# A change to a kernel

A Trainium2 kernel in Tile for eight cores. Each change is traced through the code before it is run; then its result is given, and at the end why.

## The reference

~~~python
import math
import jax, jax.numpy as jnp
from jax import lax
import numpy as np
D_MODEL = 2048
BATCH = 1
SEQ = 1024
DEPTH = 1
CHUNK = 64
HEAD_DIM = 64
N_HEADS = 16
N_KV_HEADS = 2
GROUP = N_HEADS // N_KV_HEADS
ATTN_WIDTH = N_HEADS * HEAD_DIM
KV_WIDTH = N_KV_HEADS * HEAD_DIM
WINDOW = 128
WINDOW_CHUNKS = WINDOW // CHUNK
BAND = WINDOW_CHUNKS * CHUNK
N_BUCKETS = 32
MAX_DISTANCE = 128
CONV_WIDTH = D_MODEL // 2
CONV_K = 3
D_MIX = ATTN_WIDTH + CONV_WIDTH
SPLIT_SIZES = (ATTN_WIDTH, KV_WIDTH, KV_WIDTH, ATTN_WIDTH,
               CONV_WIDTH, CONV_WIDTH, CONV_WIDTH, CONV_WIDTH)
SPLIT_POINTS = tuple(int(s) for s in np.cumsum(SPLIT_SIZES)[:-1])
IN_COLS = int(sum(SPLIT_SIZES))
EPS = 1e-6
NEG = -1e30
kernel_name = "hymba_swa_sink_shortconv_t5bias"
def rmsnorm(x, w):
    xf = x.astype(jnp.float32)
    y = xf * lax.rsqrt(jnp.mean(xf * xf, axis=-1, keepdims=True) + EPS)
    return (y * w.astype(jnp.float32)).astype(x.dtype)
def t5_bucket(rel):
    n = -rel
    half = N_BUCKETS // 2
    ret = (n < 0).astype(np.int32) * half
    n = np.abs(n)
    max_exact = half // 2
    nf = np.maximum(n, 1).astype(np.float32)
    large = max_exact + (np.log(nf / max_exact) / math.log(MAX_DISTANCE / max_exact)
                         * (half - max_exact)).astype(np.int32)
    large = np.minimum(large, half - 1)
    return ret + np.where(n < max_exact, n, large).astype(np.int32)
def band_bias(rel_bias):
    i = np.arange(CHUNK)[:, None]
    j = np.arange(BAND)[None, :]
    rel = j - (WINDOW_CHUNKS - 1) * CHUNK - i
    bucket = jnp.asarray(t5_bucket(rel))
    b = jnp.take(rel_bias.astype(jnp.float32), bucket, axis=0)
    return jnp.transpose(b, (2, 0, 1)).reshape(N_KV_HEADS, GROUP, CHUNK, BAND)
def make_band(t):
    parts = []
    for s in reversed(range(WINDOW_CHUNKS)):
        if s == 0:
            parts.append(t)
        else:
            pad = [(0, 0)] * t.ndim
            pad[1] = (s, 0)
            parts.append(jnp.pad(t, pad)[:, :-s])
    return jnp.concatenate(parts, axis=2)
def swa_sink_attention(q, k, v, sinks, rel_bias):
    b_, s_, _ = q.shape
    nc = s_ // CHUNK
    q = q.reshape(b_, nc, CHUNK, N_KV_HEADS, GROUP, HEAD_DIM)
    kb = make_band(k.reshape(b_, nc, CHUNK, N_KV_HEADS, HEAD_DIM))
    vb = make_band(v.reshape(b_, nc, CHUNK, N_KV_HEADS, HEAD_DIM))
    logits = jnp.einsum('bnqkgd,bnskd->bnkgqs', q, kb).astype(jnp.float32)
    logits = logits * (1.0 / math.sqrt(HEAD_DIM)) + band_bias(rel_bias)[None, None]
    key_back = (WINDOW_CHUNKS - 1) - jnp.arange(BAND) // CHUNK
    valid = jnp.arange(nc)[:, None] >= key_back[None, :]
    logits = jnp.where(valid[None, :, None, None, None, :], logits, NEG)
    sink = sinks.astype(jnp.float32).reshape(1, 1, N_KV_HEADS, GROUP, 1, 1)
    m = jnp.maximum(jnp.max(logits, axis=-1, keepdims=True), sink)
    p = jnp.exp(logits - m)
    denom = jnp.sum(p, axis=-1, keepdims=True) + jnp.exp(sink - m)
    p = (p / denom).astype(vb.dtype)
    o = jnp.einsum('bnkgqs,bnskd->bnqkgd', p, vb)
    return o.reshape(b_, s_, ATTN_WIDTH)
def short_gated_conv(h, c_gate, b_gate, conv_w, conv_b):
    u = c_gate * h
    up = jnp.pad(u, ((0, 0), (CONV_K - 1, 0), (0, 0)))
    s_ = u.shape[1]
    y = conv_b
    for t in range(CONV_K):
        y = y + conv_w[t] * up[:, t:t + s_]
    return b_gate * y
def setup_float32(seed: int = 0) -> dict:
    key = jax.random.key(0)
    ks = jax.random.split(key, 9)
    f32 = jnp.float32
    x = jax.random.normal(ks[0], (BATCH, SEQ, D_MODEL), f32)
    norm_w = 1.0 + 0.02 * jax.random.normal(ks[1], (DEPTH, D_MODEL), f32)
    w_in = jax.random.normal(ks[2], (DEPTH, D_MODEL, IN_COLS), f32) * D_MODEL ** -0.5
    sinks = jax.random.normal(ks[3], (DEPTH, N_HEADS), f32)
    conv_w = jax.random.normal(ks[4], (DEPTH, CONV_K, CONV_WIDTH), f32) * CONV_K ** -0.5
    conv_b = 0.01 * jax.random.normal(ks[5], (DEPTH, CONV_WIDTH), f32)
    w_out = jax.random.normal(ks[6], (DEPTH, D_MIX, D_MODEL), f32) * D_MIX ** -0.5
    rel_bias = 0.5 * jax.random.normal(ks[7], (N_BUCKETS, N_HEADS), f32)
    final_norm_w = 1.0 + 0.02 * jax.random.normal(ks[8], (D_MODEL,), f32)
    return {"x": x, "norm_w": norm_w, "w_in": w_in, "sinks": sinks,
            "conv_w": conv_w, "conv_b": conv_b, "w_out": w_out,
            "rel_bias": rel_bias, "final_norm_w": final_norm_w}
def reference_float32(x, norm_w, w_in, sinks, conv_w, conv_b, w_out, rel_bias, final_norm_w):
    for l in range(DEPTH):
        hn = rmsnorm(x, norm_w[l])
        proj = jnp.einsum('bsd,de->bse', hn, w_in[l])
        q, k, v, g_attn, h, c_gate, b_gate, g_conv = jnp.split(proj, SPLIT_POINTS, axis=-1)
        attn = swa_sink_attention(q, k, v, sinks[l], rel_bias)
        conv = short_gated_conv(h, c_gate, b_gate, conv_w[l], conv_b[l])
        mixed = jnp.concatenate([attn * jax.nn.silu(g_attn),
                                 conv * jax.nn.silu(g_conv)], axis=-1)
        x = x + jnp.einsum('bse,ed->bsd', mixed, w_out[l])
    return rmsnorm(x, final_norm_w)
_drawn_inputs = setup_float32
def setup_float32(seed=0):
    import zlib
    import numpy as np
    out = dict(_drawn_inputs(seed))
    spreads = {}
    factors = {'norm_w': 3.449, 'sinks': 64.0, 'conv_b': 61.587, 'final_norm_w': 8.186, 'rel_bias': 5.706}
    for name, (base, spread) in spreads.items():
        noise = np.random.default_rng([zlib.crc32(name.encode()), seed]).standard_normal(out[name].shape)
        drawn = base * np.exp(spread * noise) if base else spread * noise
        out[name] = __import__('jax').numpy.asarray(drawn.astype(out[name].dtype))
    for name, factor in factors.items():
        out[name] = (out[name] * factor).astype(out[name].dtype)
    return out
def setup_inputs():
    return {k: jnp.asarray(v).astype(jnp.bfloat16) for k, v in setup_float32(0).items()}
def reference(**inputs):
    out = reference_float32(**{k: v.astype(jnp.float32) for k, v in inputs.items()})
    return jax.tree.map(lambda v: v.astype(jnp.bfloat16), out)
~~~

## The kernel

This version passes the check below.

~~~python
import math
import numpy as np
import concourse.bass as bass
import concourse.tile as tile
from concourse import mybir
from concourse.masks import make_identity
from concourse.libnrt import PhysicalAddress, get_dma_mask_from_physical, logical_to_physical_core_id
from concourse.kernels.custom_comms.operand import DstId, remote_transfer
BF = mybir.dt.bfloat16
F32 = mybir.dt.float32
ALU = mybir.AluOpType
ACTF = mybir.ActivationFunctionType
AX = mybir.AxisListType
D = 2048
KT = 16
HALO = 64
TOK = 512
EPS = 1e-6
NEG8 = -8e30
def input_shard_spec():
    q = ("core_b", "hbm")
    return {
        "w_out": (None, None, q),
        "sinks": (None, q),
        "conv_w": (None, None, q),
        "conv_b": (None, q),
        "rel_bias": (None, q),
        "final_norm_w": (q,),
    }
def _onehot():
    rel = np.arange(192) - 127
    n = -rel
    half, me = 16, 8
    ret = (n < 0).astype(np.int32) * half
    n = np.abs(n)
    nf = np.maximum(n, 1).astype(np.float32)
    large = me + (np.log(nf / me) / math.log(128 / me) * (half - me)).astype(np.int32)
    large = np.minimum(large, half - 1)
    b = ret + np.where(n < me, n, large).astype(np.int32)
    e = np.zeros((32, 192), np.float32)
    e[b, np.arange(192)] = 8.0
    return e
HALF_GROUP = 4
ENGINES = 16
def _routes(parity):
    phys = [logical_to_physical_core_id(lg, parity, trn_type="TRN2") for lg in range(128)]
    table = {}
    for lg, ps in enumerate(phys):
        chip = lg - lg % 8
        rank = lg % 8
        first = chip + rank - rank % 4
        taken, group = 0, []
        for r in range(first, first + 4):
            pd = phys[r]
            free = get_dma_mask_from_physical(ps, pd) & ~taken
            eng = [e for e in range(ENGINES) if free >> e & 1][:4]
            assert len(eng) == 4
            m = sum(1 << e for e in eng)
            taken |= m
            group.append((pd, m))
        root = phys[chip]
        table[ps] = (rank, group, (root, get_dma_mask_from_physical(ps, root)))
    return table
def kernel(tc, ins, outs):
    nc = tc.nc
    x, w_in = ins["x"], ins["w_in"]
    out = outs[0]
    ET = mybir.EngineType
    routes = [_routes(0), _routes(1)]
    with (
        tc.sbuf_pool(name="sb", bufs=1) as sb,
        tc.sbuf_pool(name="wk", bufs=2) as wk,
        tc.psum_pool(name="ps", bufs=1) as ps,
        tc.tile_pool(name="dr", bufs=1, space=bass.MemoryType.DRAM) as dr,
        tc.manual_schedule(engines={ET.PE, ET.SP, ET.DVE, ET.Activation, ET.Pool}),
    ):
        warm = sb.tile([128, 512], BF, name="warm")
        nc.vector.memset(warm[:], 0.0)
        wps = ps.tile([128, 512], F32, tag="b7", name="wps")
        for _ in range(6):
            nc.tensor.matmul(wps[:], warm[:, 0:128], warm[:], start=True, stop=True)
        tabs = sb.tile([128, 2], F32, name="tabs")
        nc.vector.memset(tabs[:], 1.0)
        params = sb.tile([24, 128], BF, name="params")
        nc.scalar.dma_start(out=params[0:16, :], in_=ins["norm_w"][0].rearrange("(a b) -> a b", a=16))
        nc.scalar.dma_start(out=params[16:22, :], in_=ins["conv_w"][0].rearrange("t (a b) -> (t a) b", a=2))
        nc.scalar.dma_start(out=params[22:24, :], in_=ins["conv_b"][0].rearrange("(a b) -> a b", a=2))
        ident = sb.tile([128, 128], BF, name="ident")
        make_identity(nc, ident[:])
        pid_sp = nc.sync.partition_id()
        half_sp, cq_sp = pid_sp // 4, pid_sp % 4
        pid_g = nc.gpsimd.partition_id()
        cq_g = pid_g % 4
        pid_v = nc.vector.partition_id()
        half_v, cq_v = pid_v // 4, pid_v % 4
        xT = sb.tile([128, KT, HALO + TOK], BF, name="xT")
        Wkv = sb.tile([128, KT, 256], BF, tag="wA", name="Wkv")
        Wq = sb.tile([128, KT, 256], BF, tag="wB", name="Wq")
        Wg = sb.tile([128, KT, 2, 256], BF, tag="wC", name="Wg")
        Wc = sb.tile([128, KT, 3, 256], BF, name="Wc")
        wv = w_in[0].rearrange("(k p) c -> p k c", p=128)
        w5 = w_in[0][:, 1280:6400].rearrange("(k p) (s c) -> p k s c", p=128, s=5)
        csl = bass.ds(cq_sp * 256, 256)
        cslg = bass.ds(cq_g * 256, 256)
        ks = [(0, 1), (1, 2), (2, 4), (4, 8), (8, 12), (12, 16)]
        def load_x(k0, k1):
            nc.sync.dma_start_transpose(
                out=xT[:, k0:k1, HALO:], in_=x[0][bass.ds(half_sp * 512, 512), 128 * k0 : 128 * k1]
            )
        def load_kv(eng, k0, k1):
            eng.dma_start(out=Wkv[:, k0:k1, :], in_=wv[:, k0:k1, 1024:1280])
        load_kv(nc.scalar, 0, 2)
        nc.scalar.activation(tabs[:, 1:2], tabs[:, 0:1], ACTF.Silu)
        load_kv(nc.scalar, 2, 4)
        relb = sb.tile([32, 4], BF, name="relb")
        nc.scalar.dma_start(out=relb[:], in_=ins["rel_bias"][:, :])
        eh = nc.inline_tensor(_onehot(), name="t5_onehot")
        eh_sb = sb.tile([32, 192], F32, name="eh_sb")
        nc.scalar.dma_start(out=eh_sb[:], in_=eh[:, :])
        sink = sb.tile([128, 2], BF, name="sink")
        def load_g(eng, k0, k1, cs):
            if k1 - k0 == 1:
                eng.dma_start(out=Wg[:, k0, :, :], in_=w5[:, k0, 0:5:4, cs])
            else:
                for s in range(2):
                    eng.dma_start(out=Wg[:, k0:k1, s, :], in_=w5[:, k0:k1, 4 * s, cs])
        for k0, k1 in ks[:3]:
            load_g(nc.gpsimd, k0, k1, cslg)
        identf = sb.tile([128, 128], F32, name="identf")
        make_identity(nc, identf[:])
        for h in range(2):
            src = ins["sinks"][0].rearrange("(p h) -> h p", h=2)[h : h + 1, :]
            nc.gpsimd.dma_start(out=sink[64 * h : 64 * h + 64, :], in_=src.to_broadcast([64, 2]))
        ones = sb.tile([128, 2], F32, name="ones")
        nc.vector.memset(ones[:], 1.0)
        mhalf = sb.tile([128, 8], F32, name="mhalf")
        nc.vector.memset(mhalf[:], -0.5)
        epsb = sb.tile([128, 1], F32, name="epsb")
        nc.vector.memset(epsb[:], EPS)
        flags = sb.tile([128, 4], F32, name="flags")
        nc.vector.memset(flags[:, 0:1], 0.0)
        nc.vector.memset(flags[:, 1:2], 1.0)
        nc.vector.memset(flags[:, 2:3], NEG8)
        nc.vector.memset(flags[:, 3:4], 0.0)
        keep = sb.tile([128, 1], F32, name="keep")
        nc.vector.tensor_copy(keep[:], flags[:, bass.ds(half_v, 1)])
        negm = sb.tile([128, 1], F32, name="negm")
        nc.vector.tensor_copy(negm[:], flags[:, bass.ds(half_v + 2, 1)])
        pT_ps = ps.tile([128, 24], BF, tag="b7", name="pT_ps")
        nc.tensor.transpose(pT_ps[:], params[:], ident[0:24, 0:24])
        pT = sb.tile([128, 24], F32, name="pT")
        nc.vector.tensor_copy(pT[:], pT_ps[:])
        wps2 = ps.tile([128, 512], F32, tag="b6", name="wps2")
        for _ in range(2):
            nc.tensor.matmul(wps2[:], warm[:, 0:128], warm[:], start=True, stop=True)
        def load_group(k0, k1):
            load_x(k0, k1)
            nc.sync.dma_start(out=Wq[:, k0:k1, :], in_=wv[:, k0:k1, csl])
            if k0 >= 4:
                load_kv(nc.sync, k0, k1)
                load_g(nc.sync, k0, k1, csl)
        for k0, k1 in ks[:4]:
            load_group(k0, k1)
        relf = sb.tile([32, 4], F32, name="relf")
        t_sb = sb.tile([4, 192], BF, name="t_sb")
        xs0 = sb.tile([128, 2, HALO + TOK], BF, name="xs0")
        xs = [xs0[:, k] if k < 2 else xT[:, k] for k in range(KT)]
        acc = sb.tile([128, HALO + TOK], F32, name="acc")
        acc2 = sb.tile([128, TOK], F32, name="acc2")
        wkv = sb.tile([128, KT, 2, 64], BF, name="wkv")
        P1 = [ps.tile([128, TOK], F32, tag=f"b{i}", name=f"p1_{i}") for i in range(7)]
        def lhs1(i, k):
            if i == 0:
                return wkv[:, k, :, :].rearrange("p a b -> p (a b)")
            j = (i - 1) % 2
            if i < 3:
                return Wq[:, k, 128 * j : 128 * j + 128]
            return Wg[:, k, (i - 3) // 2, 128 * j : 128 * j + 128]
        def mm1(i, k):
            nc.tensor.matmul(P1[i][:], lhs1(i, k), xs[k][:, HALO:], start=(k == 0), stop=(k == KT - 1))
        sqs = {}
        def square(k):
            sq = wk.tile([128, TOK], F32, tag=f"w{k % 2}", name="sq")
            nc.scalar.activation(sq[:], xT[:, k, HALO:], ACTF.Square)
            sqs[k] = sq
        def scale(k):
            nc.vector.tensor_scalar(xs[k][:, HALO:], xT[:, k, HALO:], pT[:, k : k + 1], None, op0=ALU.mult)
        def accum(k):
            eng, a = (nc.vector, acc[:, HALO:]) if k % 2 == 0 else (nc.gpsimd, acc2[:])
            if k < 2:
                eng.tensor_copy(a, sqs[k][:])
            else:
                eng.tensor_add(a, a, sqs[k][:])
        def halo():
            sqh = sb.tile([128, KT, HALO], F32, name="sqh")
            nc.scalar.activation(sqh[:], xT[:, :, 0:HALO], ACTF.Square)
            nc.vector.tensor_tensor(
                xs0[:, :, 0:HALO], xT[:, 0:2, 0:HALO], pT[:, 0:2].unsqueeze(2).to_broadcast([128, 2, HALO]), op=ALU.mult
            )
            nc.vector.tensor_tensor(
                xT[:, 2:, 0:HALO], xT[:, 2:, 0:HALO], pT[:, 2:KT].unsqueeze(2).to_broadcast([128, KT - 2, HALO]), op=ALU.mult
            )
            nc.vector.tensor_reduce(acc[:, 0:HALO], sqh[:].rearrange("p k t -> p t k"), axis=AX.X, op=ALU.add)
        scr = dr.tile([4, 64, 192], BF, name="scr")
        bias = sb.tile([128, 2, 2, 128], BF, name="bias")
        def pick_kv(k0, k1):
            nc.vector.tensor_copy(
                wkv[:, k0:k1, :, :],
                Wkv[:, k0:k1, :].rearrange("p k (s h c) -> p k s h c", s=2, h=2)[:, :, :, bass.ds(cq_v // 2, 1), :].rearrange("p k s o c -> p k s (o c)"),
            )
        for k0, k1 in [(0, 2)] + ks[2:]:
            if k0 == 4:
                load_group(8, 12)
                nc.sync.dma_start_transpose(out=xT[:, :, 0:HALO], in_=x[0][bass.ds(half_sp * 448, 64), :])
                nc.sync.dma_start(out=scr[:], in_=t_sb[:].unsqueeze(1).to_broadcast([4, 64, 192]))
                load_group(12, 16)
                sf = scr[:].rearrange("h i u -> h (i u)")
                for p in range(2):
                    for h in range(2):
                        src = sf[2 * p + h : 2 * p + h + 1, 63 : 63 + 64 * 191].rearrange("o (i u) -> (o i) u", u=191)[:, 0:128]
                        nc.sync.dma_start(out=bias[64 * h : 64 * h + 64, 0, p, :], in_=src)
            if k0 == 12:
                halo()
            for k in range(k0, k1):
                square(k)
                scale(k)
                if k == k0:
                    pick_kv(k0, k1)
                if k >= 2:
                    accum(k - 2)
                if k < 12:
                    for i in (1, 2, 3, 4, 5, 6, 0):
                        mm1(i, k)
                if k == 3:
                    nc.vector.tensor_copy(relf[:], relb[:])
                    t_ps = ps.tile([4, 192], F32, tag="b7", name="t_ps")
                    nc.tensor.matmul(t_ps[:], relf[:], eh_sb[:], start=True, stop=True)
                    nc.vector.tensor_copy(t_sb[:], t_ps[:])
        accum(KT - 2)
        accum(KT - 1)
        nc.vector.tensor_add(acc[:, HALO:], acc[:, HALO:], acc2[:])
        def load_c(s, k0, k1):
            nc.sync.dma_start(out=Wc[:, k0:k1, s, :], in_=w5[:, k0:k1, 1 + s, csl])
        for s in range(3):
            for k0, k1 in ((0, 8), (8, 16)):
                load_c(s, k0, k1)
        wo = sb.tile([128, KT, 512], BF, name="wo")
        nc.sync.dma_start(out=wo[:], in_=ins["w_out"][0].rearrange("(k p) c -> p k c", p=128))
        xres = sb.tile([128, 4, 512], BF, name="xres")
        nc.sync.dma_start(
            out=xres[:],
            in_=x[0][bass.ds(half_sp * 512, 512), bass.ds(cq_sp * 512, 512)].rearrange("(t p) c -> p t c", p=128),
        )
        fw = sb.tile([128, 512], BF, name="fw")
        nc.sync.dma_start(out=fw[:], in_=ins["final_norm_w"].rearrange("(a b) -> a b", a=1).to_broadcast([128, 512]))
        for i in (0, 1):
            for k in range(12, KT):
                mm1(i, k)
        st = ps.tile([128, 8], F32, tag="b7", name="st")
        blk = [HALO, HALO + 128, HALO + 256, HALO + 384, 0]
        for j, b in enumerate(blk):
            nc.tensor.matmul(st[:, j : j + 1], acc[:, b : b + 128], ones[:, 0:1], start=True, stop=True, skip_group_check=True)
        r = sb.tile([128, 5], F32, name="r")
        nc.vector.tensor_scalar(r[:], st[:, 0:5], 1.0 / D, EPS, op0=ALU.mult, op1=ALU.add)
        nc.gpsimd.tensor_tensor(r[:], r[:], mhalf[:, 0:5], op=ALU.pow)
        bias0 = sb.tile([128, 2, 2, 128], BF, name="bias0")
        nc.vector.tensor_copy(bias[:, 1, :, :], bias[:, 0, :, :])
        nc.vector.tensor_copy(bias0[:], bias[:])
        nc.vector.tensor_scalar(bias0[:, 0, :, 0:64], bias[:, 0, :, 0:64], negm[:], None, op0=ALU.add)
        sinkf = sb.tile([128, 2], F32, name="sinkf")
        nc.vector.tensor_copy(sinkf[:], sink[:])
        for k in range(12, KT):
            mm1(2, k)
        RB = sb.tile([128, HALO + TOK], F32, name="RB")
        RBp = ps.tile([128, TOK], F32, tag="b7", name="RBp")
        for j in range(4):
            nc.tensor.matmul(RBp[:, 128 * j : 128 * j + 128], r[:, j : j + 1].to_broadcast([128, 128]), identf[:], start=True, stop=True, skip_group_check=True)
        nc.scalar.copy(RB[:, HALO:], RBp[:])
        for k in range(12, KT):
            mm1(3, k)
        hb = ps.tile([128, 2, HALO], F32, tag="b7", name="hb")
        nc.tensor.matmul(hb[:, 0, :], r[:, 4:5].to_broadcast([128, 128]), identf[:, 0:HALO], start=True, stop=True, skip_group_check=True)
        for k in range(KT):
            nc.tensor.matmul(hb[:, 1, :], lhs1(0, k), xs[k][:, 0:HALO], start=(k == 0), stop=(k == KT - 1), skip_group_check=True)
        nc.scalar.copy(RB[:, 0:HALO], hb[:, 0, :])
        for i in (4, 5, 6):
            for k in range(12, KT):
                mm1(i, k)
        kvT = sb.tile([128, HALO + TOK], BF, name="kvT")
        kT2 = sb.tile([128, HALO + TOK], BF, name="kT2")
        nc.vector.tensor_mul(kvT[:, HALO:], P1[0][:], RB[:, HALO:])
        qT = []
        for p in range(2):
            t = sb.tile([128, TOK], BF, name=f"qT{p}")
            nc.vector.tensor_mul(t[:], P1[1 + p][:], RB[:, HALO:])
            qT.append(t)
        nc.vector.tensor_mul(kvT[:, 0:HALO], hb[:, 1, :], RB[:, 0:HALO])
        nc.scalar.copy(kT2[64:128, :], kvT[0:64, :])
        sg = [sb.tile([128, TOK], BF, name=f"sg{i}") for i in range(4)]
        def silu(i):
            gs = wk.tile([128, TOK], F32, tag=f"gs{i % 2}", name="gs")
            nc.vector.tensor_mul(gs[:], P1[3 + i][:], RB[:, HALO:])
            nc.scalar.activation(sg[i][:], gs[:], ACTF.Silu)
        RB2 = sb.tile([128, HALO + TOK], F32, name="RB2")
        nc.gpsimd.tensor_mul(RB2[:], RB[:], RB[:])
        gv = Wg[:].rearrange("p (t r a) s c -> p t r (a s c)", t=2, r=8)
        yv = [
            Wkv[:].rearrange("p (r a) c -> p r (a c)", r=8),
            Wq[:].rearrange("p (r a) c -> p r (a c)", r=8),
            gv[:, 0],
            gv[:, 1],
        ]
        yss = sb.tile([128, 4, 8, 2], BF, name="yss")
        nc.gpsimd.memset(yss[:], 0.0)
        ysend = sb.tile([128, 4, 512], BF, name="ysend")
        ssend = sb.tile([128, 4, 2], BF, name="ssend")
        v_sb = sb.tile([128, 8, 64], BF, name="v_sb")
        PT = sb.tile([128, 16, 128], BF, name="PT")
        sst = {}
        def scores(s, bank):
            S = ps.tile([128, 2, 2, 128], F32, tag=bank, name="S")
            bt = bias0 if s == 0 else bias
            nc.tensor.matmul(S[:], ident[:], bt[:], start=True, stop=False, skip_group_check=True)
            for c in range(2):
                n = 2 * s + c
                for p in range(2):
                    for h in range(2):
                        r_ = slice(64 * h, 64 * h + 64)
                        kt = kvT if h == 0 else kT2
                        nc.tensor.matmul(
                            S[r_, c, p, :], qT[p][r_, 64 * n : 64 * n + 64], kt[r_, 64 * n : 64 * n + 128],
                            start=False, stop=True, skip_group_check=True,
                        )
            sst[s] = S
        def smax(s):
            S = sst[s]
            mx = wk.tile([128, 2, 2], F32, name="mx")
            nc.vector.tensor_reduce(mx[:], S[:], axis=AX.X, op=ALU.max)
            mm = wk.tile([128, 2, 2], F32, name="mm")
            nc.vector.scalar_tensor_tensor(
                mm[:], mx[:], 0.125, sinkf[:].unsqueeze(1).to_broadcast([128, 2, 2]), op0=ALU.mult, op1=ALU.max
            )
            nm = wk.tile([128, 2, 2], F32, name="nm")
            nc.vector.tensor_scalar(nm[:], mm[:], -1.0, None, op0=ALU.mult)
            sd = wk.tile([128, 2, 2], F32, name="sd")
            nc.vector.tensor_tensor(sd[:], sinkf[:].unsqueeze(1).to_broadcast([128, 2, 2]), mm[:], op=ALU.subtract)
            es = sb.tile([128, 2, 2], F32, name=f"es{s}")
            den = sb.tile([128, 2, 2], F32, name=f"den{s}")
            E = wk.tile([128, 2, 2, 128], F32, tag=f"w{s % 2}", name="E")
            for c in range(2):
                for p in range(2):
                    nc.scalar.activation(
                        E[:, c, p, :], S[:, c, p, :], ACTF.Exp, scale=0.125,
                        bias=nm[:, c, p : p + 1], accum_out=den[:, c, p : p + 1],
                    )
            nc.scalar.activation(es[:], sd[:], ACTF.Exp)
            sst[s] = (E, den, es)
        def snorm(s):
            E, den, es = sst[s]
            nc.vector.tensor_add(den[:], den[:], es[:])
            nc.vector.reciprocal(den[:], den[:])
            Pn = wk.tile([128, 2, 2, 128], BF, name="Pn")
            nc.gpsimd.tensor_tensor(Pn[:], E[:], den[:].unsqueeze(3).to_broadcast([128, 2, 2, 128]), op=ALU.mult)
            sst[s] = Pn
        def transp(s, bank):
            pt_ps = ps.tile([128, 4, 128], BF, tag=bank, name="pt_ps")
            for i in range(4):
                nc.tensor.transpose(pt_ps[:, i, :], sst[s][:, i // 2, i % 2, :], ident[:])
            nc.scalar.copy(PT[:, 4 * s : 4 * s + 4, :], pt_ps[:])
        m_at = [sb.tile([128, 2, 256], BF, name=f"m_at{t}") for t in range(2)]
        m_cA = sb.tile([128, 2, 256], BF, name="m_cA")
        m_cB = [sb.tile([128, 256], BF, name=f"m_cB{j}") for j in range(2)]
        r_at = [sb.tile([128, 4, 2, 256], BF, name=f"r_at{t}") for t in range(2)]
        r_cA = sb.tile([128, 4, 2, 256], BF, name="r_cA")
        r_cB = [sb.tile([128, 4, 256], BF, name=f"r_cB{j}") for j in range(2)]
        def values(t, bank):
            O = ps.tile([128, 2, 256], F32, tag=bank, name=f"O{t}")
            for n in range(4 * t, 4 * t + 4):
                for p in range(2):
                    for h in range(2):
                        nc.tensor.matmul(
                            O[64 * h : 64 * h + 64, p, 64 * n - 256 * t : 64 * n - 256 * t + 64], v_sb[:, n, :], PT[:, 2 * n + p, 64 * h : 64 * h + 64],
                            start=True, stop=True, skip_group_check=True,
                        )
            for p in range(2):
                nc.vector.tensor_mul(m_at[t][:, p, :], O[:, p, :], sg[p][:, 256 * t : 256 * t + 256])
        u = [sb.tile([128, 2 + TOK], F32, name=f"u{j}") for j in range(2)]
        class Conv:
            def __init__(self, part, j, dst):
                self.part, self.j, self.dst = part, j, dst
                self.t0 = HALO + 256 * part
                self.lo = self.t0 - 2 if part == 0 else self.t0
                self.nt = 258 if part == 0 else 256
            def mm(self, i):
                a, n = (self.t0, 256) if i == 2 else (self.lo, self.nt)
                t = ps.tile([128, 258], F32, tag=f"b{3 + i}", name="cps")
                for k in range(KT):
                    nc.tensor.matmul(t[:, 0:n], Wc[:, k, i, 128 * self.j : 128 * self.j + 128], xs[k][:, a : a + n], start=(k == 0), stop=(k == KT - 1))
                return t
            def h(self):
                hp = self.mm(0)
                self.hs = wk.tile([128, 258], F32, name="hs")
                nc.vector.tensor_mul(self.hs[:, 0 : self.nt], hp[:, 0 : self.nt], RB2[:, self.lo : self.lo + self.nt])
            def zpre(self):
                self.z = sb.tile([128, 256], F32, name=f"z{self.part}{self.j}")
                b0 = 256 * self.part
                nc.gpsimd.tensor_mul(self.z[:], RB[:, self.t0 : self.t0 + 256], sg[2 + self.j][:, b0 : b0 + 256])
            def c(self):
                j, b0 = self.j, 256 * self.part
                cp = self.mm(1)
                o = self.lo - HALO + 2
                nc.vector.tensor_mul(u[j][:, o : o + self.nt], self.hs[:, 0 : self.nt], cp[:, 0 : self.nt])
                if self.part == 0:
                    nc.vector.tensor_scalar(u[j][:, 0:2], u[j][:, 0:2], keep[:], None, op0=ALU.mult)
                cw = lambda t: pT[:, 16 + 2 * t + j : 17 + 2 * t + j]
                y = wk.tile([128, 256], F32, name="y")
                nc.scalar.activation(y[:], u[j][:, b0 : b0 + 256], ACTF.Identity, scale=cw(0), bias=pT[:, 22 + j : 23 + j])
                nc.vector.scalar_tensor_tensor(y[:], u[j][:, b0 + 1 : b0 + 257], cw(1), y[:], op0=ALU.mult, op1=ALU.add)
                nc.vector.scalar_tensor_tensor(y[:], u[j][:, b0 + 2 : b0 + 258], cw(2), y[:], op0=ALU.mult, op1=ALU.add)
                nc.vector.tensor_mul(self.z[:], y[:], self.z[:])
            def b(self):
                bp = self.mm(2)
                nc.vector.tensor_mul(self.dst, bp[:, 0:256], self.z[:])
        def lhs2(kk, T):
            t0 = 128 * T
            if kk < 8:
                return r_at[T // 2][:, kk // 2, kk % 2, t0 % 256 : t0 % 256 + 128]
            a, j = (kk - 8) % 4, (kk - 8) // 4
            if T < 2:
                return r_cA[:, a, j, t0 : t0 + 128]
            return r_cB[j][:, a, t0 - 256 : t0 - 128]
        def wrow(kk):
            if kk < 8:
                return kk
            return 8 + 2 * ((kk - 8) % 4) + (kk - 8) // 4
        def proj(T, c0, c1, bank):
            n = c1 - c0
            op = ps.tile([128, 512], F32, tag=bank, name=f"op{T}")
            for kk in range(KT):
                nc.tensor.matmul(op[:, 0:n], lhs2(kk, T), wo[:, wrow(kk), c0:c1], start=(kk == 0), stop=(kk == KT - 1))
            yf = wk.tile([128, 512], F32, tag="gs0", name="yf")
            nc.vector.tensor_add(yf[:, 0:n], op[:, 0:n], xres[:, T, c0:c1])
            junk = wk.tile([128, 512], F32, tag="w2", name="junk")
            ss = wk.tile([128, 1], F32, name="ss")
            nc.scalar.activation(junk[:, 0:n], yf[:, 0:n], ACTF.Square, accum_out=ss[:])
            nc.vector.tensor_mul(ysend[:, T, c0:c1], yf[:, 0:n], fw[:, c0:c1])
            return ss
        def sums(T, ss):
            nc.vector.tensor_copy(ssend[:, T, 0:1], ss[:])
            nc.vector.tensor_tensor(ssend[:, T, 1:2], ss[:], ssend[:, T, 0:1], op=ALU.subtract)
        def final(T):
            tot = wk.tile([128, 2], F32, name="tot")
            nc.vector.tensor_copy(yss[:, T, 0], ssend[:, T])
            nc.vector.tensor_reduce(tot[:], yss[:, T].rearrange("p (h a) o -> p h a o", h=2), axis=AX.XY, op=ALU.add)
            rs = wk.tile([128, 2], F32, name="rs")
            nc.scalar.activation(rs[:], tot[:], ACTF.Sqrt, scale=1.0 / D, bias=epsb[:])
            nc.vector.reciprocal(rs[:], rs[:])
            for h in range(2):
                o = yv[T][:, 4 * h : 4 * h + 4]
                if h == 0:
                    nc.vector.tensor_scalar(o[:, 0], ysend[:, T], rs[:, 0:1], None, op0=ALU.mult)
                    nc.vector.tensor_scalar(o[:, 1:4], o[:, 1:4], rs[:, 0:1], None, op0=ALU.mult)
                else:
                    nc.vector.tensor_scalar(o, o, rs[:, 1:2], None, op0=ALU.mult)
            with tc.If(pid_sp == 0, preferred_fallthrough_block=True):
                for h in range(2):
                    nc.sync.dma_start(
                        out=out[0][512 * h + 128 * T : 512 * h + 128 * T + 128, :].rearrange("p (a c) -> p a c", a=4),
                        in_=yv[T][:, 4 * h : 4 * h + 4],
                    )
        with tc.collective(
            replica_groups=[list(range(8))],
            shared_outs=[r_at[0][:], r_at[1][:], r_cA[:], r_cB[0][:], r_cB[1][:], Wkv[:], Wq[:], Wg[:], yss[:]],
            sems=10,
        ) as cc:
            def group_send(pieces):
                for arm in tc.SwitchCoreId([ET.Pool], n=256):
                    rank, group, _ = routes[arm.node_id_4 & 1][arm.pa.phys]
                    for s, src, dst in pieces:
                        transfers = []
                        for pd, m in group:
                            pa = PhysicalAddress.from_phys(pd)
                            transfers.append(remote_transfer(
                                dst_ids=[DstId(rid=pa.rid, pnc=pa.pnc)], dma_engine_mask=m,
                                remote_sem=cc.sems[s].sem, src=src, dst=dst[:, rank % 4],
                            ))
                        cc.remote_dma_fused(transfers)
                for s, src, dst in pieces:
                    cc.wait_inc(cc.sems[s], ENGINES, acquire=[dst])
            def root_send(pieces):
                for arm in tc.SwitchCoreId([ET.Pool], n=256):
                    table = routes[arm.node_id_4 & 1]
                    rank, _, (pd, m) = table[arm.pa.phys]
                    pa = PhysicalAddress.from_phys(pd)
                    for s, src, dst in pieces:
                        eng = [1 << e for e in range(ENGINES) if m >> e & 1]
                        n = len(eng) // len(src)
                        if rank:
                            cc.remote_dma_fused([
                                remote_transfer(
                                    dst_ids=[DstId(rid=pa.rid, pnc=pa.pnc)], dma_engine_mask=sum(eng[n * i : n * i + n]),
                                    remote_sem=cc.sems[s].sem, src=a, dst=b[:, rank],
                                )
                                for i, (a, b) in enumerate(zip(src, dst))
                            ])
                        else:
                            got = sum(bin(v[2][1]).count("1") for v in table.values() if v[2][0] == pd and v[0])
                            cc.wait_inc(cc.sems[s], got, acquire=dst)
            A0, A1 = Conv(0, 0, m_cA[:, 0, :]), Conv(0, 1, m_cA[:, 1, :])
            B0, B1 = Conv(1, 0, m_cB[0][:]), Conv(1, 1, m_cB[1][:])
            for i in range(4):
                silu(i)
            for cv in (A0, A1, B0, B1):
                cv.zpre()
            scores(0, "b7")
            smax(0)
            scores(1, "b0")
            smax(1)
            scores(2, "b1")
            scores(3, "b2")
            snorm(0)
            smax(2)
            A0.h()
            snorm(1)
            smax(3)
            nc.scalar.activation(tabs[:, 1:2], tabs[:, 0:1], ACTF.Sqrt)
            snorm(2)
            A0.c()
            snorm(3)
            A0.b()
            vt_ps = ps.tile([128, 8, 128], BF, tag="b6", name="vt_ps")
            for n in range(8):
                nc.tensor.transpose(vt_ps[:, n, :], kvT[:, 64 * n : 64 * n + 128], ident[:])
            nc.scalar.copy(v_sb[:], vt_ps[:, :, 64:128])
            transp(0, "b7")
            transp(1, "b0")
            A1.h()
            values(0, "b6")
            A1.c()
            A1.b()
            transp(2, "b1")
            transp(3, "b2")
            B0.h()
            values(1, "b7")
            B0.c()
            B0.b()
            group_send([(0, m_at[0][:], r_at[0][:]), (1, m_cA[:], r_cA[:]), (9, m_at[1][:], r_at[1][:]), (2, m_cB[0][:], r_cB[0][:])])
            sums(0, proj(0, 0, 512, "b0"))
            root_send([(4, [ysend[:, 0], ssend[:, 0]], [yv[0], yss[:, 0]])])
            sums(1, proj(1, 0, 512, "b1"))
            root_send([(5, [ysend[:, 1], ssend[:, 1]], [yv[1], yss[:, 1]])])
            B1.h()
            B1.c()
            B1.b()
            group_send([(3, m_cB[1][:], r_cB[1][:])])
            final(0)
            final(1)
            sums(2, proj(2, 0, 512, "b2"))
            root_send([(6, [ysend[:, 2], ssend[:, 2]], [yv[2], yss[:, 2]])])
            sa = proj(3, 0, 256, "b6")
            sb_ = proj(3, 256, 512, "b7")
            nc.vector.tensor_add(sb_[:], sa[:], sb_[:])
            sums(3, sb_)
            root_send([(7, [ysend[:, 3, 0:256]], [yv[3][:, :, 0:256]]), (8, [ysend[:, 3, 256:512], ssend[:, 3]], [yv[3][:, :, 256:512], yss[:, 3]])])
            final(2)
            final(3)
~~~

## The check

Each version is built for the chip and then run in the instruction-level simulator with its race detector on. The run must end, and the outputs must be finite and agree with the reference within bounds. A version can fail by a data race, a semaphore race, a deadlock, NaN or inf, wrong values, a read of memory that it has not written, or a refusal by the build. The simulator fills memory that was never written with NaN and refuses most reads of bytes that still belong to an earlier tile. Tile gives a tile its slot at its first write; tiles of one tag take their slots in the order in which the code first writes them, while other ready work may be reordered; a deadlock over slots is found when the kernel is built.

## Change 1, to the kernel above

~~~diff
--- before.py
+++ after.py
@@ -310,10 +310,12 @@
             gv[:, 0],
             gv[:, 1],
         ]
-        yss = sb.tile([128, 4, 8, 2], BF, name="yss")
+        ov = Wc[:].rearrange("p k s c -> p (k s c)").rearrange("p (o a c) -> p o a c", o=6, a=4)
+        yss = sb.tile([128, 4, 8, 2], F32, name="yss")
         nc.gpsimd.memset(yss[:], 0.0)
         ysend = sb.tile([128, 4, 512], BF, name="ysend")
-        ssend = sb.tile([128, 4, 2], BF, name="ssend")
+        ssend = sb.tile([128, 4, 2], F32, name="ssend")
+        nc.gpsimd.memset(ssend[:], 0.0)
         v_sb = sb.tile([128, 8, 64], BF, name="v_sb")
         PT = sb.tile([128, 16, 128], BF, name="PT")
         sst = {}
@@ -433,7 +435,7 @@
             if kk < 8:
                 return kk
             return 8 + 2 * ((kk - 8) % 4) + (kk - 8) // 4
-        def proj(T, c0, c1, bank):
+        def proj(T, c0, c1, bank, part=0):
             n = c1 - c0
             op = ps.tile([128, 512], F32, tag=bank, name=f"op{T}")
             for kk in range(KT):
@@ -441,32 +443,23 @@
             yf = wk.tile([128, 512], F32, tag="gs0", name="yf")
             nc.vector.tensor_add(yf[:, 0:n], op[:, 0:n], xres[:, T, c0:c1])
             junk = wk.tile([128, 512], F32, tag="w2", name="junk")
-            ss = wk.tile([128, 1], F32, name="ss")
-            nc.scalar.activation(junk[:, 0:n], yf[:, 0:n], ACTF.Square, accum_out=ss[:])
+            nc.scalar.activation(junk[:, 0:n], yf[:, 0:n], ACTF.Square, accum_out=ssend[:, T, part : part + 1])
             nc.vector.tensor_mul(ysend[:, T, c0:c1], yf[:, 0:n], fw[:, c0:c1])
-            return ss
-        def sums(T, ss):
-            nc.vector.tensor_copy(ssend[:, T, 0:1], ss[:])
-            nc.vector.tensor_tensor(ssend[:, T, 1:2], ss[:], ssend[:, T, 0:1], op=ALU.subtract)
         def final(T):
+            nc.vector.tensor_copy(yss[:, T, 0], ssend[:, T])
             tot = wk.tile([128, 2], F32, name="tot")
-            nc.vector.tensor_copy(yss[:, T, 0], ssend[:, T])
             nc.vector.tensor_reduce(tot[:], yss[:, T].rearrange("p (h a) o -> p h a o", h=2), axis=AX.XY, op=ALU.add)
             rs = wk.tile([128, 2], F32, name="rs")
             nc.scalar.activation(rs[:], tot[:], ACTF.Sqrt, scale=1.0 / D, bias=epsb[:])
             nc.vector.reciprocal(rs[:], rs[:])
-            for h in range(2):
-                o = yv[T][:, 4 * h : 4 * h + 4]
-                if h == 0:
-                    nc.vector.tensor_scalar(o[:, 0], ysend[:, T], rs[:, 0:1], None, op0=ALU.mult)
-                    nc.vector.tensor_scalar(o[:, 1:4], o[:, 1:4], rs[:, 0:1], None, op0=ALU.mult)
-                else:
-                    nc.vector.tensor_scalar(o, o, rs[:, 1:2], None, op0=ALU.mult)
+            o = [yv[0][:, 4 * h : 4 * h + 4] if T == 0 else ov[:, 2 * T + h - 2] for h in range(2)]
+            nc.vector.tensor_scalar(o[0][:, 0], ysend[:, T], rs[:, 0:1], None, op0=ALU.mult)
+            nc.vector.tensor_scalar(o[0][:, 1:4], yv[T][:, 1:4], rs[:, 0:1], None, op0=ALU.mult)
+            nc.vector.tensor_scalar(o[1], yv[T][:, 4:8], rs[:, 1:2], None, op0=ALU.mult)
             with tc.If(pid_sp == 0, preferred_fallthrough_block=True):
                 for h in range(2):
                     nc.sync.dma_start(
-                        out=out[0][512 * h + 128 * T : 512 * h + 128 * T + 128, :].rearrange("p (a c) -> p a c", a=4),
-                        in_=yv[T][:, 4 * h : 4 * h + 4],
+                        out=out[0][512 * h + 128 * T : 512 * h + 128 * T + 128, :].rearrange("p (a c) -> p a c", a=4), in_=o[h]
                     )
         with tc.collective(
             replica_groups=[list(range(8))],
@@ -493,19 +486,15 @@
                     rank, _, (pd, m) = table[arm.pa.phys]
                     pa = PhysicalAddress.from_phys(pd)
                     for s, src, dst in pieces:
-                        eng = [1 << e for e in range(ENGINES) if m >> e & 1]
-                        n = len(eng) // len(src)
                         if rank:
-                            cc.remote_dma_fused([
-                                remote_transfer(
-                                    dst_ids=[DstId(rid=pa.rid, pnc=pa.pnc)], dma_engine_mask=sum(eng[n * i : n * i + n]),
+                            for a, b in zip(src, dst):
+                                cc.remote_dma_fused([remote_transfer(
+                                    dst_ids=[DstId(rid=pa.rid, pnc=pa.pnc)], dma_engine_mask=m,
                                     remote_sem=cc.sems[s].sem, src=a, dst=b[:, rank],
-                                )
-                                for i, (a, b) in enumerate(zip(src, dst))
-                            ])
+                                )])
                         else:
                             got = sum(bin(v[2][1]).count("1") for v in table.values() if v[2][0] == pd and v[0])
-                            cc.wait_inc(cc.sems[s], got, acquire=dst)
+                            cc.wait_inc(cc.sems[s], got * len(src), acquire=dst)
             A0, A1 = Conv(0, 0, m_cA[:, 0, :]), Conv(0, 1, m_cA[:, 1, :])
             B0, B1 = Conv(1, 0, m_cB[0][:]), Conv(1, 1, m_cB[1][:])
             for i in range(4):
@@ -545,22 +534,22 @@
             B0.c()
             B0.b()
             group_send([(0, m_at[0][:], r_at[0][:]), (1, m_cA[:], r_cA[:]), (9, m_at[1][:], r_at[1][:]), (2, m_cB[0][:], r_cB[0][:])])
-            sums(0, proj(0, 0, 512, "b0"))
-            root_send([(4, [ysend[:, 0], ssend[:, 0]], [yv[0], yss[:, 0]])])
-            sums(1, proj(1, 0, 512, "b1"))
-            root_send([(5, [ysend[:, 1], ssend[:, 1]], [yv[1], yss[:, 1]])])
+            def both(T, *pieces):
+                return [(q, [ysend[:, T, a:b], ssend[:, T, i : i + 1]], [yv[T][:, :, a:b], yss[:, T, :, i : i + 1]]) for i, (q, a, b) in enumerate(pieces)]
+            proj(0, 0, 512, "b0")
+            root_send(both(0, (4, 0, 512)))
+            proj(1, 0, 512, "b1")
+            root_send(both(1, (5, 0, 512)))
+            final(0)
             B1.h()
             B1.c()
             B1.b()
             group_send([(3, m_cB[1][:], r_cB[1][:])])
-            final(0)
             final(1)
-            sums(2, proj(2, 0, 512, "b2"))
-            root_send([(6, [ysend[:, 2], ssend[:, 2]], [yv[2], yss[:, 2]])])
-            sa = proj(3, 0, 256, "b6")
-            sb_ = proj(3, 256, 512, "b7")
-            nc.vector.tensor_add(sb_[:], sa[:], sb_[:])
-            sums(3, sb_)
-            root_send([(7, [ysend[:, 3, 0:256]], [yv[3][:, :, 0:256]]), (8, [ysend[:, 3, 256:512], ssend[:, 3]], [yv[3][:, :, 256:512], yss[:, 3]])])
+            proj(2, 0, 512, "b2")
+            root_send(both(2, (6, 0, 512)))
+            proj(3, 0, 256, "b6")
+            proj(3, 256, 512, "b7", 1)
+            root_send(both(3, (7, 0, 256), (8, 256, 512)))
             final(2)
             final(3)
~~~

### Trace

**Step 1. The hunks in order.**
- `ov`: a new view of `Wc` as six blocks of [128, 4, 512]. `yss` and `ssend` become F32, and `ssend` gets a Pool memset.
- `proj`: gains `part`; the Square's `accum_out` goes straight into `ssend[:, T, part]`. Tag `ss` and `sums` are gone.
- `final`: the `yss` copy moves up one line. For T ≥ 1 the scaled rows go to `ov` instead of `yv[T]`, and the out DMAs read `o[h]`.
- `root_send`: each source is its own `remote_dma_fused` on the full mask `m`; the wait becomes `got * len(src)`.
- Tail: `both` builds the pieces, `final(0)` moves ahead of `B1`, and tile 3 sends both halves of its sum separately on sems 7 and 8.

**Step 2. Shapes of `ov`.** `Wc` is [128, 16, 3, 256], which is 12288 elements per partition, and 6·4·512 = 12288. The index `2 * T + h - 2` gives 0, 1 for T=1, then 2, 3 for T=2 and 4, 5 for T=3, so every block is used once and none is out of range. `o[0][:, 0]` is [128, 512], like `ysend[:, T]`. `o[0][:, 1:4]` is [128, 3, 512], like `yv[T][:, 1:4]`. `yv[1]` is `Wq` with r=8, a=2, so 512 columns. `yv[2]` and `yv[3]` come from `gv`, with a·s·c = 1·2·256 = 512. The out DMA's view is [128, 4, 512] as well.

**Step 3. Is `Wc` still read when `ov` is written?** Its readers are the matmuls in `Conv.mm`: `Wc[:, k, i, ...]`. The last Conv is B1, and `B1.b()` is traced before `final(1)`, the first writer of `ov`. `final(0)`, which now precedes B1, takes the branch `yv[0][:, 4 * h : 4 * h + 4] if T == 0` and leaves `Wc` alone. Tile makes the DVE writes wait for the PE reads because both go through the same tile. `Wc` is not in `shared_outs`, so no remote core writes there. The out DMAs read blocks that nothing rewrites.

**Step 4. Who writes each `ssend` and `yss` word?** `ssend` is zeroed on Pool. The ACT accumulator then writes column 0 for T = 0, 1, 2 and columns 0 and 1 for T=3. Column 1 for the first three stays zero and is read by `final`'s copy, so it is written. On core 0, `yss[:, T, rank, 1]` for T<3 receives no remote data, but `nc.gpsimd.memset(yss[:], 0.0)` covers it. The reduce sums four ranks by two columns in F32. The old pair was a bf16 high part plus remainder; now it is one full F32 sum, or two half-row sums for T=3. Does `accum_out` add onto old contents? `den` in `smax` receives it with no earlier write and passes, so it must overwrite; a zeroed column would give the same sum either way.

**Step 5. Transfer shapes.** For `both(3, (7, 0, 256), (8, 256, 512))`, piece 0 has sources `ysend[:, 3, 0:256]` and `ssend[:, 3, 0:1]`, with destinations `yv[3][:, :, 0:256]` and `yss[:, 3, :, 0:1]`. Taking `b[:, rank]` gives [128, 256] and [128, 1], equal to the sources in shape and dtype. The small row is 4 bytes, as it was with two bf16. Destinations of the two pieces and of the seven ranks are disjoint bytes. The Trainium skill's DMA page notes read-modify-write under 512 B; the earlier 4-byte rows of neighbouring ranks were adjacent too, but that does not settle the chip's behaviour. At access-pattern level no two writes overlap.

**Step 6. Semaphore counts.** Formerly the engines of `m` were divided between sources, so one piece gave popcount(m) increments per sender. Now each source uses all of `m`, giving 2·popcount(m) per sender. `got` sums popcount over the non-zero ranks bound for this root, and the wait is `got * 2`. With, say, 8 engines: got = 56, increments 7·2·8 = 112, wait 112. Could different increments meet it early? The wait is for the whole total, so every increment of both transfers is needed. Sems 4 to 8 are each used by one piece. The acquire list holds both destinations, and for T=3 both waits precede `final(3)`, which therefore reads both columns after arrival.

**Step 7. Does moving `final(0)` close a cycle?** On core 0, DVE and ACT stop in `final(0)` until Pool has met sem 4. That needs every other core's proj(0), whose `lhs2` for T=0 reads `r_at[0]` and `r_cA`. Those come from the first `group_send`, which every core issues before it. None needs `r_cB[1]`, which depends on B1. Pool's next item, `root_send` 5, needs `proj(1)`, traced before `final(0)` on PE, ACT and DVE; the other cores' tile 1 likewise needs `r_cA` and `r_at[0]` only. The other cores' `final(0)` depends at most on their own Pool arm for sem 4, which sends and leaves. B1 on core 0 then runs, and the group exchange on sem 3 follows. No loop exists. PSUM tags b3 to b5 for B1 were last read by B0, so `final(0)` takes no bank.

**Step 8. `final(0)` in place.** `o[0][:, 1:4]` is exactly `yv[0][:, 1:4]`, an identical range rather than a shifted overlap, so the two-port hazard for partial overlaps does not apply. Remote writes to `yv[0]` are complete by sem 4. On non-root cores `yv` holds weights and the h=1 sum is zero; Sqrt with `epsb` and the reciprocal give about 1000, which is finite, and only core 0 stores because of `tc.If(pid_sp == 0`.

**Step 9. Neighbours, legality and space.** The new Pool memset follows another memset of a different tile and reads nothing; ACT's later writes are ordered behind it by Tile. A [128, 1] F32 accumulator column in SBUF is a legal ACT output. ACT's Sqrt now lies before B1's Identity, a cheap function that the ScalarE page puts in every set. Growth is 144 bytes, partly returned by `ss`, against a total of about 196 KB of some 213 KB, so space closes.

**Step 10. Weighing.** No fault was found. The riskiest new access is the write of `Wc` through `ov`, closed by `B1.b()` standing before `final(1)`. Next is the doubled wait, closed by `got * len(src)`. How `remote_dma_fused` keeps its internal accounting is not printed. The forecast is that this version passes.

Verdict before the run: it passes the check (chance of passing: 84 in 100).

### Result

The version passed the check.

## Why change 1 passed

A near version gave wrong values:

~~~text
AssertionError: relative error 1.002480e+00 > 2e-2
assert 1.0024803834801335 < 0.02
~~~

From that version to this one:

~~~diff
--- before.py
+++ after.py
@@ -453,5 +453,5 @@
             nc.scalar.activation(rs[:], tot[:], ACTF.Sqrt, scale=1.0 / D, bias=epsb[:])
             nc.vector.reciprocal(rs[:], rs[:])
-            o = [ov[:, (2 * T + h) % 6] for h in range(2)]
+            o = [yv[0][:, 4 * h : 4 * h + 4] if T == 0 else ov[:, 2 * T + h - 2] for h in range(2)]
             nc.vector.tensor_scalar(o[0][:, 0], ysend[:, T], rs[:, 0:1], None, op0=ALU.mult)
             nc.vector.tensor_scalar(o[0][:, 1:4], yv[T][:, 1:4], rs[:, 0:1], None, op0=ALU.mult)
~~~

The easiest place to break is the order of `final(0)` against the last gated convolution. The change moves `final(0)` ahead of `B1.h()`, while `ov` views `Wc`, whose weights B1 still reads in `Wc[:, k, i, 128 * self.j : 128 * self.j + 128]`. The line that keeps it right is `o = [yv[0][:, 4 * h : 4 * h + 4] if T == 0 else ov[:, 2 * T + h - 2] for h in range(2)]`: tile 0 is scaled in place, and `ov` is first written in `final(1)`, after `B1.b()`.

The near version used `ov[:, (2 * T + h) % 6]`, so `final(0)` wrote blocks 0 and 1. These are elements 0 to 4095 of `Wc`; at 768 elements per k they cover k = 0 to 4 whole and slice s = 0 of k = 5. Tile keeps the code order of conflicting accesses, so B1 then multiplied by the finite values that `final(0)` had written in place of weights (scaled output rows on core 0; on the other cores the core's own `ysend` rows and old `Wkv` contents, scaled), and no race arose. That gives wrong values, matching the 1.002480 relative error; the message names no tensor. Reusing blocks 0 and 1 at T=3 is likely harmless there, since Tile orders that write after tile 0's out DMAs.

The rule comes from the code and Tile's ordering: dependencies follow the order written, so a buffer may be reused only after its last reader there.

The trace in hindsight. Step 3 decided it: it found `Wc`'s last reader in B1 and the `T == 0` branch that leaves `Wc` alone. Step 7 is false in "DVE and ACT stop in `final(0)` until Pool has met sem 4": `cc.wait_inc` by default executes nothing and holds no engine. The DVE write and reads of `yss` and `yv[0]` wait for the count themselves, with ACT's Sqrt behind `tot`. Its conclusion that no loop exists stands. Other numbers recount: 12288 elements in six blocks, 144 bytes of growth, wait 112 for the assumed eight engines. The pass settles, in the simulator, the accounting of `remote_dma_fused` that step 10 left open, and the accumulator into a zeroed column. Step 5's doubt about 4-byte remote rows on a chip stays open.

To carry over. When a change moves a stage earlier and lets it write into a spent weight buffer, map each block index to the buffer's elements and check that the first write stands after the last reader in code order. A core's own write to a tile that is not in `shared_outs`, so that no remote core writes there, placed too early and with finite values, is ordered by Tile without a race and shows only as wrong values.
